# A change to a kernel

A Trainium2 kernel in Tile. Each change is traced through the code before it is run; then its result is given, and at the end why.

## The inputs

From the reference program:

~~~python
D_MODEL = 1024
BATCH = 1
SEQ = 512
DEPTH = 2
HEAD_DIM = 64
SB_HEADS = 4
MLA_HEADS = 4
RWKV_HEADS = 8
SB_WIDTH = SB_HEADS * HEAD_DIM
MLA_WIDTH = MLA_HEADS * HEAD_DIM
RWKV_WIDTH = RWKV_HEADS * HEAD_DIM
MIX_WIDTH = SB_WIDTH + MLA_WIDTH + RWKV_WIDTH
MLA_Q_LORA = 192
MLA_KV_LORA = 128
MLA_NOPE_DIM = 64
MLA_ROPE_DIM = 32
MLA_V_DIM = HEAD_DIM
ROPE_THETA = 10000.0
RWKV_DECAY_LORA = 64
RWKV_AAA_LORA = 64
RWKV_GATE_LORA = 128
RWKV_GN_EPS = 64e-5
SB_COLS = 3 * SB_WIDTH
MLA_COLS = MLA_Q_LORA + MLA_KV_LORA + MLA_ROPE_DIM
RWKV_COLS = 3 * RWKV_WIDTH + RWKV_DECAY_LORA + RWKV_AAA_LORA + RWKV_GATE_LORA
IN_COLS = SB_COLS + MLA_COLS + RWKV_COLS
D_FF = 2816
CONV_WIDTH = 3
Q_BLOCK = 128
LN_EPS = 1e-5
RMS_EPS = 1e-6
DEEPNORM_ALPHA = (2 * DEPTH) ** 0.25
DEEPNORM_BETA = (8 * DEPTH) ** -0.25
N_MIXERS = 2
N_LAYERS_A = (DEPTH + N_MIXERS - 1) // N_MIXERS
N_LAYERS_B = DEPTH // N_MIXERS
LRU_WIDTH = D_MODEL
LRU_HEADS = 4
CONV_WIDTH_2 = 4
LRU_C = 8.0
def setup_inputs(seed=0):
    out = dict(first_inputs(seed))
    for name, value in second_inputs(seed + 1).items():
        if name != "x":
            out[name + "_2"] = value
    return out
def setup_inputs(seed=0):
    import zlib
    import numpy as np
    out = dict(_drawn_inputs(seed))
    spreads = {}
    factors = {'mla_q_norm': 8.0,
     'mla_kv_norm': 8.0,
     'rwkv_w2': 8.0,
     'rwkv_a0': 7.211,
     'rwkv_k_k': 5.611,
     'rwkv_k_a': 4.78,
     'rwkv_gn_g': 8.0,
     'rwkv_gn_b': 8.0,
     'ffn_conv_b': 8.0,
     'norm_mix_g_2': 3.414,
     'lru_b_y_2': 8.0,
     'lru_b_in_2': 5.911,
     'lru_conv_b_2': 5.516,
     'lru_b_a_2': 8.0,
     'lru_b_x_2': 8.0,
     'lru_b_out_2': 22.199,
     'norm_ffn_g_2': 3.641,
     'pool_scale_2': 4.137}
    for name, (base, spread) in spreads.items():
        noise = np.random.default_rng([zlib.crc32(name.encode()), seed]).standard_normal(out[name].shape)
        drawn = base * np.exp(spread * noise) if base else spread * noise
        out[name] = __import__('jax').numpy.asarray(drawn.astype(out[name].dtype))
    for name, factor in factors.items():
        out[name] = (out[name] * factor).astype(out[name].dtype)
    return out
~~~

## The kernel

This version passes the check below. Parts that the changes do not touch are left out, as marked.

~~~python
import itertools
import math
from contextlib import ExitStack
import numpy as np
import concourse.bass as bass
import concourse.tile as tile
from concourse import mybir
F32 = mybir.dt.float32
F32R = mybir.dt.float32r
AF = mybir.ActivationFunctionType
ALU = mybir.AluOpType
AX = mybir.AxisListType
P = 128
S = 512
D = 1024
NK = D // P
DFF = 2816
NF1 = DFF // P
DFF2 = 4096
NF2 = DFF2 // P
# ... lines 21 to 27 stand in the diff
    if _PCOLS:
        return _PCOLS
    at = 0
    def add(name, n):
        nonlocal at
        _PCOLS[name] = (at, n)
        at += n
    for l in range(DEPTH):
        for n, c in (("mu", 14), ("w0", 4), ("a0", 4), ("kk", 4), ("ka", 4), ("rk", 4), ("gng", 4), ("gnb", 4),
                     ("ln1g", 8), ("ln1b", 8), ("cw", 66), ("cb", 22), ("ln2g", 8), ("ln2b", 8),
# ... lines 38 to 51 left out
def host_layout(i):
# ... lines 53 to 56 left out
    pc = _pcols()
    prm = np.zeros((P, pc["_total"][0]), f)
# ... lines 59 to 63 left out
    for l in range(DEPTH):
# ... lines 65 to 83 left out
        cols = [rw[:, 1536:1664], rw[:, 1664:1792]]
# ... lines 85 to 115 left out
    def bd(w):
        return w.reshape(4, 2, P, 256).transpose(0, 2, 1, 3)
    o["l_wax"] = np.ascontiguousarray(np.stack([bd(i["lru_w_a_2"][0]), bd(i["lru_w_x_2"][0])], 2))
    o["p_w"] = np.ascontiguousarray(bd(i["pool_w_2"][0]).reshape(2, 2, P, 2, 256).transpose(0, 2, 1, 3, 4))
    o["f_w1"] = np.stack([_blk(i["ffn_w1_2"][l]) for l in range(DEPTH)])
    o["f_w2"] = np.stack([_blk(i["ffn_w2_2"][l]) for l in range(DEPTH)])
    put("by", _cols(i["lru_b_y_2"][0]))
    put("bin", _cols(i["lru_b_in_2"][0]))
    put("cw2", np.concatenate([_cols(i["lru_conv_w_2"][0][t]) for t in range(4)], 1))
    put("cb2", _cols(i["lru_conv_b_2"][0]))
    put("ba", _cols(i["lru_b_a_2"][0].reshape(-1)))
    put("bx", _cols(i["lru_b_x_2"][0].reshape(-1)))
    put("lam", _cols(i["lru_lambda_2"][0]))
    put("bo", _cols(i["lru_b_out_2"][0]))
# ... lines 130 to 135 stand in the diff
    strict = (s64[:, None] < t64[None]).astype(f)
    incl = (s64[:, None] <= t64[None]).astype(f)
    ident = np.eye(P, dtype=f)
# ... lines 139 to 153 left out
    at = 0
# ... lines 155 to 178 left out
    o["con4"] = np.concatenate(bands + late + first, 1).astype(f)
# ... lines 180 to 184 left out
WINDOWS = (2, 4, 8, 16)
LNAT = ((1, 0), (1, 1), (1, 6))
LNLAG = 2
# ... lines 188 to 194 stand in the diff
        self.tc, self.nc, self.a, self.out, self.dbg = tc, tc.nc, a, out, dbg or {}
        ep = ctx.enter_context
        self.cp = ep(tc.tile_pool(name="cp", bufs=1))
        self.xp = ep(tc.tile_pool(name="xp", bufs=1))
        self.psp = ep(tc.tile_pool(name="psp", bufs=1, space=bass.MemoryType.PSUM))
        self.wp = ep(tc.tile_pool(name="wp", bufs=1))
        self.dp = ep(tc.tile_pool(name="dp", bufs=1, space=bass.MemoryType.DRAM))
        self.n = 0
    def nm(self, s):
        self.n += 1
        return f"{s}_{self.n}"
    def slot(self, name="t", shape=(P, S), dt=F32, tag=None, bufs=None):
        pool, dtag, dbufs = self.phase
        if tag == "xh":
            pool, bufs = self.xp, 16
        elif tag == "ho":
            pool, bufs = self.xp, 2
        elif tag is None:
            tag, bufs = dtag, dbufs
        else:
            bufs = bufs or self.tags[tag]
        return pool.tile(list(shape), dt, tag=tag, name=self.nm(name), bufs=bufs)
    def slotr(self, name="r", tag=None):
        return self.slot(name, dt=F32R, tag=tag)
    def ps(self, name="ps", shape=(P, S), tag="ps"):
        if tag == "ps":
            tag = next(self.cyc)
        tag = tag.rstrip("!")
        bufs = PSB[tag]
        return self.psp.tile(list(shape), F32, tag=tag, name=self.nm(name), bufs=bufs)
    def tiny(self, w, name="ty"):
        return self.cp.tile([P, w], F32, tag=f"ty{w}", name=self.nm(name), bufs=12)
    def tap(self, name, tiles):
        if name in self.dbg:
            ap = self.dbg[name]
            for k, t in enumerate(tiles):
                self.nc.sync.dma_start(ap[k], t)
    def tapx(self, name):
        if name in self.dbg:
            if self.x:
# ... lines 235 to 249 stand in the diff
        xh, xl = x
        nc = self.nc
        nc.tensor.matmul(out, hi[:, k, cols], xh, start=start, stop=False)
        nc.tensor.matmul(out, hi[:, k, cols], xl, start=False, stop=False)
        nc.tensor.matmul(out, lo[:, k, cols], xh, start=False, stop=stop)
    def split(self, t, tag=None):
        nc = self.nc
        hi, lo = self.slotr("xh", tag), self.slotr("xl", tag)
        nc.scalar.activation(hi, t, AF.Copy)
        nc.vector.tensor_tensor(lo, t, hi.bitcast(F32), op=ALU.subtract)
        return hi, lo
    def gemm(self, src, xs):
        ps = self.ps("g")
        nk = len(xs)
        for k0 in range(0, nk, 8):
            kn = min(8, nk - k0)
            w = self.wload(src[:, k0:k0 + kn], kn, P)
            for k in range(kn):
                self.mm3(ps, w, k, xs[k0 + k], k0 + k == 0, k0 + k == nk - 1)
        return ps
    def gemm_late(self, srcs, xs, n):
        ps = [self.ps("g") for _ in srcs]
# ... lines 272 to 278 left out
    def gemm2(self, w, xs):
        ps = [self.ps("g") for _ in w]
        for k in range(NK):
            for z in range(len(w)):
                self.mm3(ps[z], w[z], k, xs[k], k == 0, k == NK - 1)
        return ps
    def fold(self, y, g, tag="xh"):
        nc = self.nc
        hi, lo = self.slotr("fh", tag), self.slotr("fl", tag)
        nc.scalar.activation(hi, y, AF.Identity, scale=g)
        nc.vector.scalar_tensor_tensor(lo, y, g, hi.bitcast(F32), op0=ALU.mult, op1=ALU.subtract)
        return hi, lo
    def vecs(self, cols):
        v = self.cp.tile([P, 8, 4], F32, tag="vec", name=self.nm("vec"), bufs=8)
# ... lines 293 to 310 stand in the diff
            for z in range(nb):
                w.append((self.wload(srcs[z], NK, P, z == 2), self.raw))
                todo.extend((z, k, self.raw) for k in range(NK))
            small(NK * nb)
            for k in range(NK):
                while len(xs) < min(k + 3, NK):
                    next(feed)
                for z in range(2):
                    self.mm3(ps[z], w[z][0], k, xs[k], k == 0, k == NK - 1)
            for _ in feed:
                pass
            w2 = w[2]
        for z in range(2 if feed else 0, nb):
            w, raw = w2 if feed and z == 2 else (self.wload(srcs[z], NK, P), self.raw)
            last = NK if z >= 2 else NK - 1
            for k in range(NK):
                if k < last:
                    self.mm3(ps[z], w, k, xs[k], k == 0, k == NK - 1)
                if not feed:
                    todo.append((z, k, raw))
                    small(rate[z])
                for p in at:
                    if p == (z, k):
                        next(stats, None)
            if z == 0:
                w0 = w
            if z == 1 and not feed:
# ... lines 338 to 345 stand in the diff
        a, n = _pcols()[name]
        return self.prm_t[:, a + j:a + j + 1]
    def prms(self, name):
        a, n = _pcols()[name]
        return self.prm_t[:, a:a + n]
    def con(self, name):
        a, n = _CON[name]
        return self.con_t[:, a:a + n]
    def setup(self):
        nc, cp, a = self.nc, self.cp, self.a
        def xs():
            for k in range(NK):
                t = self.slot("x")
                nc.sync.dma_start(t, a["xT"][k])
# ... lines 360 to 363 left out
        self.xhl = self.splits(xs(), 0, "xh")
        self.xd = a["xT"]
        self.prm_t = cp.tile([P, _pcols()["_total"][0]], F32, name="prm_t")
        nc.sync.dma_start(self.prm_t, a["prm"])
        self.con_t = cp.tile([P, a["con"].shape[1]], F32, name="con_t")
# ... lines 369 to 403 left out
    def stats_add(self, y, mean=True, eng=None):
# ... lines 405 to 417 left out
    def unfold(self, ps, c, rws, tag=None):
        nc = self.nc
        t = self.slot("uf", tag=tag)
        nc.vector.tensor_tensor(t, ps, rws[0], op=ALU.mult)
        for j, r in enumerate(rws[1:]):
            nc.vector.scalar_tensor_tensor(t, r, c[:, j:j + 1], t, op0=ALU.mult, op1=ALU.add)
        n = len(rws) - 1
        nc.scalar.activation(t, t, AF.Identity, bias=c[:, n:n + 1])
        return t
    def row_copy(self, r):
        t = self.slot("rowc")
        self.nc.scalar.activation(t, r, AF.Copy)
        return t
# ... lines 431 to 437 left out
    def rows(self, stat, n, tag="ps"):
        ps = self.ps("row", tag=tag)
        for b in range(4):
            self.nc.tensor.matmul(ps[:, b * P:(b + 1) * P], stat[:, b:b + 1].to_broadcast([P, P]), self.ident,
                                  start=True, stop=True)
        return ps
    def stats_end(self, width, eps, mean=True, tags=("av", "ps")):
        for _ in self.stats_steps(width, eps, mean, tags):
            pass
        return self.ra, self.rb
    def stats_steps(self, width, eps, mean=True, tags=("av", "ps")):
        nc = self.nc
        ps = self.ps("st", tag=tags[0])
# ... lines 451 to 459 left out
        if mean:
# ... lines 461 to 465 left out
            nc.vector.tensor_tensor(v2, v, mm, op=ALU.subtract)
            v = v2
        r = self.tiny(4)
        nc.gpsimd.tensor_tensor(r, v, self.mhalf[:, 0:4], op=ALU.pow)
        if mean:
# ... lines 471 to 479 stand in the diff
        w = self.cp.tile([P, 3, 8], F32, name="wsum")
        for j, (p, q) in enumerate(((g, g), (g, b), (b, b))):
            nc.vector.tensor_tensor(w[:, j], p, q, op=ALU.mult)
        cw = self.tiny(4, "cw")
        nc.vector.tensor_reduce(cw[:, 0:3], w, axis=AX.X, op=ALU.add)
        pc = self.ps("wc")
        nc.tensor.matmul(pc[:, 0:3], self.one1.to_broadcast([P, P]), cw[:, 0:3], start=True, stop=True)
        self.wc = self.cp.tile([P, 3], F32, name="wc")
        for j, (p, q) in enumerate(((1.0, 0.0), (2.0, 0.0), (1.0, 1e-6))):
            nc.vector.tensor_scalar(self.wc[:, j:j + 1], pc[:, j:j + 1], p / D, q, op0=ALU.mult, op1=ALU.add)
        self.sw = None
# ... lines 491 to 503 left out
    def double_steps(self):
        nc = self.nc
        V, T, G = nc.vector, nc.tensor, nc.gpsimd
        ps = self.ps("st", tag="av")
        for j, t in enumerate([self.s1, self.s2] + self.sw):
            for b in range(4):
                T.matmul(ps[:, 4 * j + b:4 * j + b + 1], t[:, b * P:(b + 1) * P], self.one1, start=True, stop=True)
                if b % 2:
                    yield
        s1, s2, sa, sb, sd = (ps[:, 4 * j:4 * j + 4] for j in range(5))
        m, v, mm, r, n, rr, r1, n1, t1, t2, q = (self.tiny(4) for _ in range(11))
        V.tensor_scalar(m, s1, 1.0 / D, None, op0=ALU.mult)
        V.tensor_scalar(v, s2, 1.0 / D, 1e-5, op0=ALU.mult, op1=ALU.add)
        V.tensor_tensor(mm, m, m, op=ALU.mult)
        V.tensor_tensor(v, v, mm, op=ALU.subtract)
        G.tensor_tensor(r, v, self.mhalf[:, 0:4], op=ALU.pow)
        V.scalar_tensor_tensor(n, m, -1.0, r, op0=ALU.mult, op1=ALU.mult)
        V.tensor_tensor(t1, r, sa, op=ALU.mult)
        V.scalar_tensor_tensor(t1, sd, 2.0, t1, op0=ALU.mult, op1=ALU.add)
        V.tensor_tensor(t2, n, sb, op=ALU.mult)
        V.scalar_tensor_tensor(t1, t2, 2.0, t1, op0=ALU.mult, op1=ALU.add)
        V.tensor_tensor(t1, t1, r, op=ALU.mult)
        V.tensor_scalar(t2, n, self.wc[:, 0:1], self.wc[:, 1:2], op0=ALU.mult, op1=ALU.add)
        V.tensor_tensor(t2, t2, n, op=ALU.mult)
        V.scalar_tensor_tensor(q, t1, 1.0 / D, t2, op0=ALU.mult, op1=ALU.add)
        V.tensor_scalar(q, q, self.wc[:, 2:3], None, op0=ALU.add)
        G.tensor_tensor(rr, q, self.mhalf[:, 0:4], op=ALU.pow)
        V.tensor_tensor(r1, r, rr, op=ALU.mult)
        V.tensor_tensor(n1, n, rr, op=ALU.mult)
        yield
        self.ra = self.row_copy(self.rows(r, 4, "av"))
        self.rb = self.row_copy(self.rows(n, 4, "ps!"))
        yield
        self.rr = self.row_copy(self.rows(rr, 4, "ps!"))
        yield
# ... lines 539 to 545 stand in the diff
        for k in range(NK):
            t = self.slot("ln")
            nc.vector.tensor_tensor(t, ys[k], self.ra, op=ALU.mult)
            nc.gpsimd.tensor_tensor(t, t, self.rb, op=ALU.add)
            xk = self.slot("x")
            nc.scalar.activation(xk, t, AF.Identity, scale=self.prm(g, k), bias=self.prm(b, k))
            yield xk
    def split_hi(self, t, tag=None):
        hi = self.slotr("xh", tag)
        self.nc.scalar.activation(hi, t, AF.Copy)
        return hi
    def split_lo(self, t, hi, tag=None):
        lo = self.slotr("xl", tag)
        self.nc.vector.tensor_tensor(lo, t, hi.bitcast(F32), op=ALU.subtract)
        return hi, lo
    def splits(self, gen, lag, tag=None):
        q, out = [], []
        for t in gen:
            q.append((t, self.split_hi(t, tag)))
            if len(q) > lag:
                out.append(self.split_lo(*q.pop(0), tag))
        for e in q:
            out.append(self.split_lo(*e, tag))
        return out
    def layer_norm(self, ys, g, b):
        xs = []
        def cols():
# ... lines 573 to 579 stand in the diff
        self.xd = xd
    def residual(self, src, xs, gcol, tag, first=(), more=None, alpha=ALPHA, ahead=1):
        self.stats_begin()
        ys, fx = [], []
        xin = [self.xin(m) for m in range(ahead)]
        for m in range(NK):
            if m + ahead < NK:
# ... lines 587 to 596 stand in the diff
        self.ys, self.fx = ys, fx
    def rms_norm(self, gcol, scol):
        nc = self.nc
        for k in range(NK):
            t = self.slot("rm")
            nc.vector.tensor_tensor(t, self.x[k], self.ra, op=ALU.mult)
# ... lines 603 to 608 stand in the diff
        if i == 0:
            e = self.cp.tile([P, 8], F32, name="lam_e")
            A.activation(e, self.prms("lam"), AF.Abs)
            A.activation(e, e, AF.Exp, scale=-1.0)
            A.activation(e, e, AF.Ln, bias=1.0)
            n = self.cp.tile([P, 8], F32, name="lam_n")
            V.tensor_scalar(n, self.prms("lam"), -1.0, 0.0, op0=ALU.mult, op1=ALU.max)
            V.tensor_tensor(n, n, e, op=ALU.add)
            self.pl4 = self.cp.tile([P, 8], F32, name="pl4")
# ... lines 618 to 633 stand in the diff
        for h, (s, g) in enumerate(((1, "nmg"), (4, "nfg"))):
            nc.vector.scalar_tensor_tensor(gm[:, 8 * h:8 * h + 8], mod[:, 8 * s:8 * s + 8], 1.0,
                                           self.prms(f"{g}{i}"), op0=ALU.add, op1=ALU.mult)
        self.mods.append((mod, gm))
    def shift_mix(self, ps, l, j, tag, bufs=None):
        nc = self.nc
        t = self.slot("mix", tag=tag, bufs=bufs)
        nc.scalar.activation(t, ps, AF.Identity, scale=self.omu[:, 14 * l + j:14 * l + j + 1])
        nc.vector.scalar_tensor_tensor(t[:, 1:], ps[:, 0:S - 1], self.prm(f"mu{l}", j), t[:, 1:],
                                       op0=ALU.mult, op1=ALU.add)
        return t
    def pre_tile(self, n, shape=(P, S), bufs=1):
        return self.slot(n, shape, tag="p")
    def rwkv_pre(self, l, hp, r, k, v, st):
        nc = self.nc
        V, A, G, T = nc.vector, nc.scalar, nc.gpsimd, nc.tensor
# ... lines 650 to 657 left out
        pa = self.ps("pa", tag="rw")
        T.matmul(pa, wt[64:128, 0], st["wd"][64:128, :], start=True, stop=True)
        a = pt_("a")
        A.activation(a, pa, AF.Tanh, scale=0.5, bias=self.wah[:, 8 * l + 4 + hp:8 * l + 5 + hp])
        V.tensor_scalar(cs, cs, 0.5, 0.5, op0=ALU.mult, op1=ALU.add)
        V.tensor_tensor_scan(cs, self.rst, cs, 0.0, op0=ALU.mult, op1=ALU.add)
# ... lines 664 to 670 left out
        V.tensor_tensor(km, km, k, op=ALU.mult)
# ... lines 672 to 691 left out
        pc = p3[:, :, 63:64].to_broadcast([P, 8, 64])
# ... lines 693 to 698 left out
        be = a
        V.scalar_tensor_tensor(be, a, 1.0, kraw, op0=ALU.add, op1=ALU.mult)
        V.tensor_tensor(be, be, pi, op=ALU.mult)
        beh = pt_("beh")
        V.tensor_tensor(c3(beh), c3(be), pc, op=ALU.mult)
        ka = pi
        V.tensor_tensor(ka, km, pi, op=ALU.mult)
        kah = km
        V.tensor_tensor(c3(kah), c3(ka), pc, op=ALU.mult)
# ... lines 708 to 722 left out
        nb = self.slot("nb", (P, 4, 2, 64), tag="grp")
        V.tensor_tensor(nb, pbe, nq.unsqueeze(3).to_broadcast([P, 4, 2, 64]), op=ALU.mult)
# ... lines 725 to 733 left out
        V.tensor_tensor(bv, v, pb, op=ALU.mult)
        AD = [self.slot("AD", (P, 2, 4, 64), tag="grp") for _ in range(2)]
        Bm, Em = pt_("B", (P, 2, 4, 64)), pt_("E", (P, 2, 4, 64))
        for j in range(2):
            yield
            rows = slice(64 * j, 64 * j + 64)
# ... lines 740 to 774 left out
        V = nc.vector
# ... lines 776 to 808 left out
    def rwkv_join(self, s, d2, n):
        nc = self.nc
        V, A, T = nc.vector, nc.scalar, nc.tensor
# ... lines 812 to 826 left out
        pg = self.ps("pg", (P, 2, 4, 32), tag="rw")
# ... lines 828 to 845 left out
    def rwkv_post(self, l, hp, s, st, put):
        nc = self.nc
        V, A, T, G = nc.vector, nc.scalar, nc.tensor, nc.gpsimd
# ... lines 849 to 857 left out
        rt, M, N, y3 = rtm[:, 0], rtm[:, 1], s["N0"], s["EV"]
        G.tensor_tensor(M, s["pc"].unsqueeze(2).to_broadcast([P, 8, 64]),
                        self.con("i2").unsqueeze(1).to_broadcast([P, 8, 64]), op=ALU.mult)
# ... lines 861 to 887 left out
        py = self.ps("py", (P, 8, 64), tag="rw")
# ... lines 889 to 903 left out
        m, mm, v, rs, nm = (self.tiny(8) for _ in range(5))
        V.tensor_scalar(m, pstf[:, 0:8], 1.0 / 64, None, op0=ALU.mult)
        V.tensor_scalar(v, pstf[:, 8:16], 1.0 / 64, 64e-5, op0=ALU.mult, op1=ALU.add)
        V.tensor_tensor(mm, m, m, op=ALU.mult)
        V.tensor_tensor(v, v, mm, op=ALU.subtract)
# ... lines 909 to 919 left out
        V.tensor_tensor(y, y, pra, op=ALU.mult)
        V.tensor_tensor(y, y, prb, op=ALU.add)
# ... lines 922 to 924 left out
        pg = self.ps("pgate", tag="rw")
        T.matmul(pg, s["wt"][:, 1], st["gd"], start=True, stop=True)
        V.tensor_tensor(y2, y2, pg, op=ALU.mult)
# ... lines 928 to 930 left out
        A, T, V = nc.scalar, nc.tensor, nc.vector
# ... lines 932 to 959 left out
        V, A, T = nc.vector, nc.scalar, nc.tensor
# ... lines 961 to 977 left out
    def mla_rows(self, qts, kts, qb):
        nc = self.nc
        V, A, T = nc.vector, nc.scalar, nc.tensor
# ... lines 981 to 983 left out
        for j in range(2):
# ... lines 985 to 989 left out
            nb = self.tiny(1)
# ... lines 991 to 1016 left out
    def blocks(self, todo):
        w = self.wload(todo[0][0], NK, P)
        for i, (src, then) in enumerate(todo):
            ps = self.ps("g")
            for k in range(NK):
                self.mm3(ps, w, k, self.xhl[k], k == 0, k == NK - 1)
                if k == 3 and i + 1 < len(todo):
                    w1 = self.wload(todo[i + 1][0], NK, P)
# ... lines 1025 to 1029 left out
    def mixer(self, l):
        nc, a = self.nc, self.a
        V, A, T = nc.vector, nc.scalar, nc.tensor
# ... lines 1033 to 1036 left out
        mix, mixf = [None] * 8, {}
# ... lines 1038 to 1052 left out
        def post(hp, d2, put):
            yield from self.rwkv_join(self.sts[hp], d2, hp % 2)
            yield from self.rwkv_post(l, hp, self.sts[hp], self.st, put)
        kr, vr = [one(f"kr{q}") for q in range(2)], []
        def keys():
            vt = [one(f"vr{q}") for q in range(2)]
            for kv in range(2):
                w2 = [self.wload(a["w_inv"][l, kv, q], 4, 256) for q in range(2)]
                for bp in range(2):
                    ps = self.ps("kv")
                    for b in range(2):
                        bs = slice((2 * bp + b) * P, (2 * bp + b + 1) * P)
                        o = ps[:, b * 256:(b + 1) * 256]
                        for k in range(NK):
                            wh, wl = w2[k // 4]
                            xh, xl = self.xhl[k]
# ... lines 1069 to 1177 left out
        todo = [take(hp, q) for hp in (0, 1) for q in range(3)]
# ... lines 1179 to 1185 left out
        more = [take(hp, q) for hp in (2, 3) for q in range(3)]
        n0 = len(todo) - 3
        for _ in self.blocks(todo[:n0]):
# ... lines 1189 to 1201 left out
        for _ in range(F[2]):
# ... lines 1203 to 1211 left out
        for _ in fill:
# ... lines 1213 to 1215 left out
        yd = self.dp.tile([NK, P, S], F32, tag="xd", name=self.nm("yd"), bufs=2)
# ... lines 1217 to 1231 left out
        for _ in range(F[7]):
# ... lines 1233 to 1236 left out
        for _ in proj:
            pass
        for k in (6, 7):
            mix[k] = self.split(mixf[k], "xh")
        return mix
    def run_until(self, gen, done):
        while not done():
            next(gen)
    def ffn1(self, l, mix):
        nc, a = self.nc, self.a
        V, A = nc.vector, nc.scalar
        last = l == DEPTH - 1
        src = [a["w_o"][l, m][:, 4:8] for m in range(NK)]
        mix = [mix[k] for k in ORDER[4:]]
# ... lines 1251 to 1272 stand in the diff
                                   op1=ALU.add)
            V.scalar_tensor_tensor(t[:, 2:], pa[:, 0:S - 2], self.prm(f"cw{l}", f), t[:, 2:], op0=ALU.mult,
                                   op1=ALU.add)
            A.activation(t, t, AF.Gelu)
# ... lines 1277 to 1289 stand in the diff
        for _ in gen:
# ... lines 1291 to 1299 stand in the diff
        for z, f in enumerate((self.win0, self.win1)):
            f(l + 1, self.unfold(pf[z], c[:, z], rws))
        self.handed = self.st
# ... lines 1303 to 1309 left out
    def gelu_branch(self, ps, m):
        nc = self.nc
        V, A = nc.vector, nc.scalar
        u = self.slot("gy")
        A.activation(u, ps, AF.Identity, bias=self.prm("by", m))
# ... lines 1315 to 1317 left out
        V.tensor_tensor(q, q, u, op=ALU.mult)
        A.activation(q, q, AF.Tanh)
        V.scalar_tensor_tensor(u, q, 1.0, u, op0=ALU.add, op1=ALU.mult)
        return u
    def lru(self, fold):
        nc, a = self.nc, self.a
        V, A, T, G = nc.vector, nc.scalar, nc.tensor, nc.gpsimd
        l = DEPTH - 1
# ... lines 1326 to 1333 stand in the diff
        V.tensor_scalar(bah, self.prms("ba"), 0.5, None, op0=ALU.mult)
# ... lines 1335 to 1342 stand in the diff
        self.x, h, hi, self.hl = [], [], [], []
        t, u = {}, {}
        for i in range(NK + 4):
            if i < NK:
                t[i] = self.slot("ln")
                V.tensor_tensor(t[i], self.ys[i], self.ra, op=ALU.mult)
                G.tensor_tensor(t[i], t[i], self.rb, op=ALU.add)
            k = i - 1
            if 0 <= k < NK:
                self.x.append(self.slot("x"))
                A.activation(self.x[k], t[k], AF.Identity, scale=self.prm(f"ln2g{l}", k), bias=self.prm(f"ln2b{l}", k))
# ... lines 1354 to 1369 left out
        us, xr, xh = {}, {}, {}
# ... lines 1371 to 1395 left out
        def gates(hd, w):
            for m in range(2):
                k0 = 2 * hd + m
                for z, g, b in ((0, gr, bah), (1, gi, bxh)):
                    ps = self.ps("gate")
                    hi, lo = (t[:, 2 * z:2 * z + 2] for t in w)
# ... lines 1402 to 1452 left out
        ps = block(w.pop(0), self.hl)
# ... lines 1454 to 1458 left out
        ps = block(w.pop(0), self.hl)
# ... lines 1460 to 1518 left out
        self.fx = []
# ... lines 1520 to 1535 left out
    def pool_group(self, g):
        nc, a = self.nc, self.a
        T, A = nc.tensor, nc.scalar
        mod = self.mods[1][0]
        hi, lo = self.wload(a["p_w"][g // 2][:, g % 2], 2, 256)
        raw = self.raw
        zs = []
        for h in range(2):
            ps = self.ps("z", (P, 2, 256))
            for b in range(2):
                ts = slice((2 * h + b) * P, (2 * h + b + 1) * P)
                for k in range(2):
                    xh, xl = self.pfx[2 * g + k]
                    T.matmul(ps[:, b], xh[:, ts], hi[:, k], start=k == 0, stop=False)
                    T.matmul(ps[:, b], xl[:, ts], hi[:, k], start=False, stop=False)
                    T.matmul(ps[:, b], xh[:, ts], lo[:, k], start=False, stop=k == 1)
            zs.append(ps)
        ps = self.ps("sw", (P, 256))
        for k in range(2):
            T.matmul(ps, mod[:, 2 * g + k:2 * g + k + 1].to_broadcast([P, P]), raw[:, k], start=k == 0, stop=k == 1)
        sw = self.slot("sw", (P, 256))
        A.activation(sw, ps, AF.Copy)
        if g < 3:
            for h in range(2):
                t = self.slot("z", (P, 2, 256))
                A.activation(t, zs[h], AF.Copy)
                zs[h] = t
        self.pz.append((zs, sw))
    def pool_consts(self):
        nc, a = self.nc, self.a
        n = P + 16
        w = self.cp.tile([P, 64], F32, name="pw1")
        nc.sync.dma_start(w, a["con4"][:, 8 * n:8 * n + 64])
        self.pw1 = [w[:, 16 * g:16 * g + 16] for g in range(4)]
        self.bands = []
        for j in range(4):
            t, r = self.slot("band", (P, 2, n)), self.slot("band", (P, 2, n), F32R)
            nc.sync.dma_start(t, a["con4"][:, 2 * j * n:(2 * j + 2) * n].rearrange("p (j t) -> p j t", t=n))
            nc.gpsimd.tensor_copy(r, t)
            self.bands += [r[:, 0], r[:, 1]]
    def pool_mix(self, mod, gm):
        nc, a = self.nc, self.a
        V, A, T, G = nc.vector, nc.scalar, nc.tensor, nc.gpsimd
        ps2 = self.cp.tile([P, 8], F32, name="ps2")
        V.tensor_tensor(ps2, mod[:, 16:24], self.prms("psc"), op=ALU.mult)
        for g, w in enumerate(WINDOWS):
# ... lines 1582 to 1586 left out
        V.tensor_scalar(v, pst[:, 0:4], 1.0 / D, 1e-6, op0=ALU.mult, op1=ALU.add)
# ... lines 1588 to 1591 left out
        def scaled(g):
            zs, sw = self.pz[g]
            zr[g] = []
            for h in range(2):
# ... lines 1596 to 1599 left out
                hi, lo = (self.slot("zr", (P, 2, 256), F32R) for _ in range(2))
# ... lines 1601 to 1614 left out
        def update(g, m, ps):
# ... lines 1616 to 1626 left out
            if self.s2 is None:
# ... lines 1628 to 1636 left out
            for m in range(2):
                update(g, m, ps[m])
                yield
    def ffn2(self, i):
# ... lines 1641 to 1654 stand in the diff
        self.stats_begin()
        for g in range(2):
            hid = []
            for f in range(16 * g, 16 * g + 16):
                if f < nf:
                    ps = self.unfold(pf[f], c[:, f], rws)
                elif f == nf:
                    p2 = self.gemm2(w23, hl)
                    ps = p2[0]
                elif f == nf + 1:
                    ps = p2[1]
                else:
                    ps = self.gemm(a["f_w1"][i, f], hl)
# ... lines 1668 to 1672 left out
            for m in range(NK):
# ... lines 1674 to 1677 left out
                if g == 1:
                    self.stats_add(x, mean=False)
                    if i == 0:
# ... lines 1681 to 1683 left out
                        self.pfx.append(self.fold(x, self.mods[1][1][:, m:m + 1], "xh"))
# ... lines 1685 to 1688 left out
    def pool(self, ctx, name, n, tag="s", cyc=("ps", "rw", "at", "ps", "rw", "at", "rw")):
        self.cyc = itertools.cycle(cyc)
        self.tags = {}
        self.phase = (ctx.enter_context(self.tc.tile_pool(name=name, bufs=1)), tag, n)
# ... lines 1693 to 1699 stand in the diff
                if l == 0:
                    self.setup()
                mix = self.mixer(l)
            with ExitStack() as c:
                self.pool(c, f"ff{l}", NSLOT)
                fold = self.ffn1(l, mix)
                if l == DEPTH - 1:
                    self.second(fold)
    def second(self, fold):
        nc, a = self.nc, self.a
        V, A = nc.vector, nc.scalar
        for i in range(DEPTH):
            mod, gm = self.mods[i]
            if i == 0:
                self.lru(fold)
                self.tap("mx_0", self.x)
            else:
                self.fx = []
            self.ffn2(i)
            self.tap(f"ff_{i}", self.x)
        ra, _ = self.stats_end(float(D), 1e-6, mean=False)
        for k in range(NK):
            t = self.slot("fin")
            V.scalar_tensor_tensor(t, self.x[k], self.prm("fng", k), ra, op0=ALU.mult, op1=ALU.mult)
# ... lines 1724 to 1743 left out
~~~

## The check

Each version is built for the chip and then run in the instruction-level simulator with its race detector on. The run must end, and the outputs must be finite and agree with the reference within bounds. A version can fail by a data race, a semaphore race, a deadlock, NaN or inf, wrong values, a read of memory that it has not written, or a refusal by the build. The simulator fills memory that was never written with NaN and refuses most reads of bytes that still belong to an earlier tile. Tile gives a tile its slot at its first write; tiles of one tag take their slots in the order in which the code first writes them, while other ready work may be reordered; a deadlock over slots is found when the kernel is built.

## Change 1, to the kernel above

~~~diff
--- before.py
+++ after.py
@@ -21,7 +21,9 @@
 DEPTH = 2
 ALPHA = (2 * DEPTH) ** 0.25
 CDEC = math.exp(-0.5)
-NSLOT = 53
+UPLAG = 2
+EARLY = dict(w=0, s=0, c=0, x=0, r=0, m=0, t=0, l=0, p=0)
+NSLOT = 47
 BIG = 1e30
 _PCOLS = {}
 def _pcols():
@@ -130,6 +132,9 @@
     put("psc", _cols(i["pool_scale_2"][0]))
     put("fng", _cols(i["final_norm_g_2"]))
     o["prm"] = prm
+    blocks = [o["w_in"][1][0:2], *o["w_up"][1][0:2], o["l_win"][0:4], o["f_w1"][0][0:2], o["f_w1"][1][0:3]]
+    o["wT"] = np.concatenate(blocks).transpose(0, 3, 2, 1).reshape(-1, P, D)
+    o["rows"] = np.stack([i["ln2_g"][0], i["ln2_b"][0], i["ln1_g"][1], i["ln1_b"][1]]).reshape(4, 1, D)
     p = np.arange(P)
     s64 = p % 64
     t64 = np.arange(64)
@@ -188,7 +193,7 @@
 LAT = [(1, k) for k in range(8)] + [(2, 0), (2, 1), (2, 1), (2, 5), (3, 1), (3, 3)]
 ORDER = (0, 1, 4, 5, 2, 6, 7, 3)
 PSB = dict(ps=2, rw=3, at=2, av=1)
-_NAMES = ["xT", "prm", "con", "con2", "con3", "con4", "w_in", "w_inv", "small", "w_o", "w_up", "w_dn", "w_mod", "c", "l_wy",
+_NAMES = ["xT", "prm", "con", "con2", "con3", "con4", "w_in", "w_inv", "small", "w_o", "w_up", "w_dn", "w_mod", "c", "wT", "rows", "l_wy",
           "l_win", "l_wout", "l_wax", "p_w", "f_w1", "f_w2"]
 class K:
     def __init__(self, ctx, tc, a, out, dbg=None):
@@ -235,15 +240,19 @@
                 return self.tap(name, self.x)
             for k in range(NK):
                 self.nc.sync.dma_start(self.dbg[name][k], self.xd[k])
+    def early(self, name):
+        return self.tc.high_priority(offset=EARLY[name])
     def wload(self, src, kk, cols, spare=False):
         nc = self.nc
         raw = self.raw = self.wp.tile([P, kk, cols], F32, tag="raw", name=self.nm("raw"), bufs=3)
-        nc.sync.dma_start(raw, src)
+        with self.early("w"):
+            nc.sync.dma_start(raw, src)
         pool, n = (self.phase[0], 1) if spare else (self.wp, 2)
         hi = pool.tile([P, kk, cols], F32R, tag="whi", name=self.nm("whi"), bufs=n)
         lo = pool.tile([P, kk, cols], F32R, tag="wlo", name=self.nm("wlo"), bufs=n)
-        nc.scalar.activation(hi, raw, AF.Copy)
-        nc.vector.tensor_tensor(lo, raw, hi.bitcast(F32), op=ALU.subtract)
+        with self.early("s"):
+            nc.scalar.activation(hi, raw, AF.Copy)
+            nc.vector.tensor_tensor(lo, raw, hi.bitcast(F32), op=ALU.subtract)
         return hi, lo
     def mm3(self, out, w, k, x, start, stop, cols=slice(0, P)):
         hi, lo = w
@@ -293,18 +302,39 @@
         for j in range(4):
             self.nc.vector.tensor_copy(v[:, :, j], cols[min(j, len(cols) - 1)])
         return v
+    def row(self, v):
+        d = self.dp.tile([8, P], F32, tag="vrow", name=self.nm("vrow"), bufs=8)
+        self.nc.sync.dma_start(d.rearrange("k p -> p k"), v)
+        return d.rearrange("(o k) p -> o (k p)", o=1)
+    def dots(self, z0, n, rows):
+        nc = self.nc
+        c = self.dot[z0] = self.cp.tile([P, n, 4], F32, name=f"dot{z0}")
+        rt = []
+        for r in rows:
+            rt.append(self.slot("cr", (P, D), tag="cr", bufs=3))
+            nc.sync.dma_start(rt[-1], r.to_broadcast([P, D]))
+        for z in range(n):
+            raw, o = (self.slot("rawm", (P, D), tag="rawm", bufs=3) for _ in range(2))
+            nc.sync.dma_start(raw, self.a["wT"][z0 + z])
+            for j, r in enumerate(rt):
+                nc.vector.scalar_tensor_tensor(raw if j == len(rt) - 1 else o, raw, 1.0, r, op0=ALU.mult, op1=ALU.mult,
+                                               accum_out=c[:, z, j:j + 1])
+                yield
     def gemm_fold(self, srcs, xs, vec, stats, at=LNAT, rate=(1, 0, 1, 1), feed=None):
         nc = self.nc
         nb = len(srcs)
         ps = [self.ps("gf", tag=("rw", "rw", "rw", "at")[z]) for z in range(nb)]
-        pc = self.ps("gc", (P, nb, 4), tag="at")
+        own = vec is not None
+        if own:
+            pc = self.ps("gc", (P, nb, 4), tag="at")
         todo = []
         def small(n):
-            while n and todo:
-                z, k, raw = todo.pop(0)
-                nc.tensor.matmul(pc[:, z], raw[:, k], vec[:, k], start=z == k == 0,
-                                 stop=z == nb - 1 and k == NK - 1)
-                n -= 1
+            with self.early("c"):
+                while own and n and todo:
+                    z, k, raw = todo.pop(0)
+                    nc.tensor.matmul(pc[:, z], raw[:, k], vec[:, k], start=z == k == 0,
+                                     stop=z == nb - 1 and k == NK - 1)
+                    n -= 1
         if feed:
             next(feed)
             w = []
@@ -338,8 +368,10 @@
                 self.mm3(ps[0], w0, NK - 1, xs[NK - 1], False, True)
                 self.mm3(ps[1], w, NK - 1, xs[NK - 1], False, True)
         small(NK * nb)
-        c = self.cp.tile([P, nb, 4], F32, tag="gfc", name=self.nm("gfc"), bufs=2)
-        nc.scalar.activation(c, pc, AF.Copy)
+        c = None
+        if own:
+            c = self.cp.tile([P, nb, 4], F32, tag="gfc", name=self.nm("gfc"), bufs=2)
+            nc.scalar.activation(c, pc, AF.Copy)
         self.cyc = itertools.cycle(("ps", "ps", "at", "rw", "rw", "at", "rw"))
         return ps, c
     def prm(self, name, j=0):
@@ -471,9 +503,10 @@
             nm = self.tiny(4)
             nc.vector.scalar_tensor_tensor(nm, m, -1.0, r, op0=ALU.mult, op1=ALU.mult)
         yield
-        self.ra, self.rb = self.row_copy(self.rows(r, 4, tags[0])), None
-        if mean:
-            self.rb = self.row_copy(self.rows(nm, 4, tags[1]))
+        with self.early("t"):
+            self.ra, self.rb = self.row_copy(self.rows(r, 4, tags[0])), None
+            if mean:
+                self.rb = self.row_copy(self.rows(nm, 4, tags[1]))
     def weighted_sums(self):
         nc, l = self.nc, DEPTH - 1
         g, b = self.prms(f"ln2g{l}"), self.prms(f"ln2b{l}")
@@ -539,7 +572,8 @@
         self.rws = [self.row_copy(self.rows(r1, 4, "av")), self.row_copy(self.rows(n1, 4, "ps!")), self.rr]
     def xin(self, k, tag=None):
         t = self.slot("xin", tag=tag)
-        self.nc.sync.dma_start(t, self.xd[k])
+        with self.early("x"):
+            self.nc.sync.dma_start(t, self.xd[k])
         return t
     def ln_cols(self, ys, g, b):
         nc = self.nc
@@ -573,7 +607,8 @@
             for xk in self.ln_cols(ys, g, b):
                 xs.append(xk)
                 yield xk
-        self.xhl = self.splits(cols(), LNLAG, "xh")
+        with self.early("l"):
+            self.xhl = self.splits(cols(), LNLAG, "xh")
         xd = self.dp.tile([NK, P, S], F32, tag="xd", name=self.nm("xd"), bufs=2)
         for k, xk in enumerate(xs):
             self.nc.sync.dma_start(xd[k], xk)
@@ -587,10 +622,11 @@
                 xin.append(self.xin(m + ahead))
             ps = first[m] if m < len(first) else self.gemm(src[m], xs)
             y = self.slot("y")
-            self.nc.vector.scalar_tensor_tensor(y, xin[m], alpha, ps, op0=ALU.mult, op1=ALU.add)
+            with self.early("r"):
+                self.nc.vector.scalar_tensor_tensor(y, xin[m], alpha, ps, op0=ALU.mult, op1=ALU.add)
+                fx.append(self.fold(y, gcol(m), tag))
             self.stats_add(y, eng=self.nc.gpsimd if len(xs) < NK and m < NK - 1 else None)
             ys.append(y)
-            fx.append(self.fold(y, gcol(m), tag))
             if more:
                 more(m, y)
             yield
@@ -603,6 +639,8 @@
             h = self.slot("h")
             nc.scalar.activation(h, t, AF.Identity, scale=gcol(k), bias=scol(k))
             yield h
+    def dots_last(self):
+        yield from self.dots(12, 3, [self.row(self.mods[1][0][:, 24:32])])
     def modulation(self, i):
         nc = self.nc
         V, A = nc.vector, nc.scalar
@@ -618,16 +656,17 @@
             V.tensor_scalar(self.pl4, n, 4.0, None, op0=ALU.mult)
             self.nl8 = self.cp.tile([P, 8], F32, name="nl8")
             V.tensor_scalar(self.nl8, n, -8.0, None, op0=ALU.mult)
-        cr = self.slot("cr", (P, D), tag="cr", bufs=1)
-        raw = self.slot("rawm", (P, D), tag="rawm", bufs=2)
+        cr = self.slot("cr", (P, D), tag="cr", bufs=3)
+        raw = self.slot("rawm", (P, D), tag="rawm", bufs=3)
         nc.sync.dma_start(raw, self.a["c"].to_broadcast([P, D]))
         A.activation(cr, raw, AF.Sigmoid)
         V.tensor_tensor(cr, cr, raw, op=ALU.mult)
         mod = self.cp.tile([P, 48], F32, name=f"mod{i}")
         for j in range(48):
-            raw = self.slot("rawm", (P, D), tag="rawm", bufs=2)
-            nc.sync.dma_start(raw, self.a["w_mod"][i, j])
-            V.scalar_tensor_tensor(raw, raw, 1.0, cr, op0=ALU.mult, op1=ALU.mult, accum_out=mod[:, j:j + 1])
+            raw = self.slot("rawm", (P, D), tag="rawm", bufs=3)
+            with self.early("m"):
+                nc.sync.dma_start(raw, self.a["w_mod"][i, j])
+                V.scalar_tensor_tensor(raw, raw, 1.0, cr, op0=ALU.mult, op1=ALU.mult, accum_out=mod[:, j:j + 1])
             yield
         V.tensor_tensor(mod, mod, self.prms(f"bmod{i}"), op=ALU.add)
         gm = self.cp.tile([P, 16], F32, name=f"gmod{i}")
@@ -1251,22 +1290,28 @@
         first = self.gemm_late(src[0:2], mix, 3)
         for _ in self.residual(src, mix, lambda k: self.prm(f"ln1g{l}", k), None, first, alpha=1.0, ahead=1):
             pass
-        vec = self.vecs([self.prms(f"ln1g{l}"), self.prms(f"ln1b{l}")])
+        vec = None if last else self.vecs([self.prms(f"ln1g{l}"), self.prms(f"ln1b{l}")])
         pf, c = self.gemm_fold([a["w_up"][l, f, z] for f in range(2) for z in range(2)], self.fx, vec,
                                self.stats_steps(float(D), 1e-5))
+        c = self.dot[2] if last else c
         w1 = [self.wload(a["w_up"][l, 2, z], NK, P) for z in range(2)]
         rws = [self.ra, self.rb]
         self.layer_norm(self.ys, f"ln1g{l}", f"ln1b{l}")
-        hid = []
-        gen = self.modulation(l)
-        for f in range(NF1):
-            if f < 2:
-                pa, pg = (self.unfold(pf[2 * f + z], c[:, 2 * f + z], rws) for z in range(2))
-            elif f == 2:
-                pa, pg = self.gemm2(w1, self.xhl)
-            else:
-                pa = self.gemm(a["w_up"][l, f, 0], self.xhl)
-                pg = self.gemm(a["w_up"][l, f, 1], self.xhl)
+        hid, todo = [], []
+        rows = a["rows"]
+        if last:
+            mod, gm = self.mods[0]
+            fold, v1 = (self.cp.tile([P, 8], F32, name=n) for n in ("lnfold", "lnfold1"))
+            V.tensor_tensor(fold, self.prms(f"ln2g{l}"), gm[:, 0:8], op=ALU.mult)
+            V.tensor_tensor(v1, self.prms(f"ln2b{l}"), gm[:, 0:8], op=ALU.mult)
+            gen = itertools.chain(self.dots(6, 4, [self.row(v) for v in (fold, v1, mod[:, 0:8])]),
+                                  self.dots(10, 2, [self.row(mod[:, 24:32])]), self.modulation(l), self.dots_last())
+        else:
+            gen = itertools.chain(self.modulation(l), self.dots(0, 2, rows[0:2]), self.dots(2, 4, rows[2:4]))
+        def post(f, pa, pg):
+            with self.early("p"):
+                post_(f, pa, pg)
+        def post_(f, pa, pg):
             t = self.slot("cv")
             A.activation(t, pa, AF.Identity, scale=self.prm(f"cw{l}", 2 * NF1 + f), bias=self.prm(f"cb{l}", f))
             V.scalar_tensor_tensor(t[:, 1:], pa[:, 0:S - 1], self.prm(f"cw{l}", NF1 + f), t[:, 1:], op0=ALU.mult,
@@ -1277,13 +1322,26 @@
             h = self.slot("hd")
             V.tensor_tensor(h, t, pg, op=ALU.mult)
             hid.append(self.split(h))
-            next(gen, None)
-        fold, more = self.prms(f"ln2g{l}"), None
+            for _ in range(1 + f % 2):
+                next(gen, None)
+        for f in range(NF1):
+            if f < 2:
+                todo.append((f, None, None))
+                continue
+            if f == 2:
+                todo.append((f, *self.gemm2(w1, self.xhl)))
+            else:
+                todo.append((f, *(self.gemm(a["w_up"][l, f, z], self.xhl) for z in range(2))))
+            while len(todo) > (UPLAG if f < NF1 - 1 else 0):
+                g, pa, pg = todo.pop(0)
+                if g < 2:
+                    pa, pg = (self.unfold(pf[2 * g + z], c[:, 2 * g + z], rws) for z in range(2))
+                post(g, pa, pg)
+        more = None
         if last:
             more = self.weighted_sums()
-            mod, gm = self.mods[0]
-            fold = self.cp.tile([P, 8], F32, name="lnfold")
-            V.tensor_tensor(fold, self.prms(f"ln2g{l}"), gm[:, 0:8], op=ALU.mult)
+        else:
+            fold = self.prms(f"ln2g{l}")
         for _ in self.residual(a["w_dn"][l], hid, lambda k: fold[:, k:k + 1], "xh", (), more):
             for _ in range(4):
                 next(gen, None)
@@ -1291,9 +1349,9 @@
             pass
         if last:
             return fold
-        vec = self.vecs([self.prms(f"ln2g{l}"), self.prms(f"ln2b{l}")])
-        pf, c = self.gemm_fold([a["w_in"][l + 1, z] for z in range(2)], self.fx, vec,
+        pf, _ = self.gemm_fold([a["w_in"][l + 1, z] for z in range(2)], self.fx, None,
                                self.stats_steps(float(D), 1e-5))
+        c = self.dot[0]
         rws = [self.ra, self.rb]
         self.layer_norm(self.ys, f"ln2g{l}", f"ln2b{l}")
         self.st = {}
@@ -1326,8 +1384,6 @@
         mod, gm = self.mods[0]
         nf = 4
         small = lambda n: self.cp.tile([P, 8], F32, name=n)
-        v1 = small("lnfold1")
-        V.tensor_tensor(v1, self.prms(f"ln2b{l}"), gm[:, 0:8], op=ALU.mult)
         n2, n4, bah, bxh, gb, qm = (small(n) for n in ("n2", "n4", "bah", "bxh", "gb", "qm"))
         V.tensor_scalar(n2, self.pl4, 0.5, None, op0=ALU.mult)
         V.tensor_scalar(n4, self.pl4, -1.0, None, op0=ALU.mult)
@@ -1335,8 +1391,8 @@
         V.tensor_scalar(bxh, self.prms("bx"), 0.5, None, op0=ALU.mult)
         V.tensor_tensor(gb, mod[:, 16:24], self.prms("bo"), op=ALU.mult)
         V.tensor_scalar(qm, mod[:, 16:24], 0.25, None, op0=ALU.mult)
-        pf, c = self.gemm_fold([a["l_win"][m] for m in range(nf)], self.fx, self.vecs([fold, v1, mod[:, 0:8]]),
-                               self.double_steps(), LAT, (1, 0, 2, 2))
+        pf, _ = self.gemm_fold([a["l_win"][m] for m in range(nf)], self.fx, None, self.double_steps(), LAT)
+        c = self.dot[6]
         w = [self.wload(a["l_win"][m], NK, P) for m in range(nf, nf + 2)]
         for m in range(nf):
             V.tensor_tensor(c[:, m, 3:4], c[:, m, 2:3], self.prm("bin", m), op=ALU.add)
@@ -1641,14 +1697,14 @@
         nc, a = self.nc, self.a
         V, A = nc.vector, nc.scalar
         mod, gm = self.mods[i]
-        vec = self.vecs([mod[:, 24:32]])
+        c = self.dot[(10, 12)[i]]
         nf = 2 if i == 0 else 3
         srcs = [a["f_w1"][i, f] for f in range(nf)]
         stats = self.stats_steps(float(D), 1e-6, False)
         if i == 0:
-            pf, c = self.gemm_fold(srcs, self.fx, vec, stats, ((1, 0), (1, 5)))
+            pf, _ = self.gemm_fold(srcs, self.fx, None, stats, ((1, 0), (1, 5)))
         else:
-            pf, c = self.gemm_fold(srcs, self.fx, vec, stats, ((2, 0), (2, 5)), (2, 2, 1), self.pool_mix(mod, gm))
+            pf, _ = self.gemm_fold(srcs, self.fx, None, stats, ((2, 0), (2, 5)), feed=self.pool_mix(mod, gm))
         w23 = [self.wload(a["f_w1"][i, f], NK, P) for f in (nf, nf + 1)]
         hl = self.splits(self.rms_norm(lambda k: gm[:, 8 + k:9 + k], lambda k: mod[:, 24 + k:25 + k]), 2, "xh")
         rws = [self.ra]
@@ -1693,7 +1749,7 @@
     def build(self):
         nc, a = self.nc, self.a
         V, A = nc.vector, nc.scalar
-        self.mods = []
+        self.mods, self.dot = [], {}
         for l in range(DEPTH):
             with ExitStack() as c:
                 self.pool(c, f"mx{l}", 20, "grp", ("ps",))
~~~

### Trace

1. Hunks in order.
 - `NSLOT` goes 53 to 47. `UPLAG = 2` and an all-zero `EARLY` appear.
 - Host inputs `wT` and `rows` are added, and named in `_NAMES`.
 - `early()` wraps loads, splits, small matmuls, row copies, `xin`, folds, layer norm and modulation.
 - `row()` sends a [128,8] vector to a DRAM tile `vrow` (8 bufs).
 - `dots()` writes `self.dot[z0]` by DVE accumulation, tags `cr` (3) and `rawm` (3).
 - `gemm_fold` takes `vec=None`: no `pc` bank, no small matmuls.
 - `residual` folds before its statistics.
 - `modulation` moves to three buffers.
 - `ffn1` delays post-processing by two pairs and chains the `dots` generators.
 - `lru` and `ffn2` read `self.dot`; `build` creates the dict.

2. Are the `wT` indices right? `w_in[1][0:2]` gives 0,1. `*w_up[1][0:2]` gives two arrays of two blocks, 2..5, in order 2f+z. `l_win[0:4]` gives 6..9, `f_w1[0][0:2]` 10,11 and `f_w1[1][0:3]` 12..14. The calls are `dots(0,2)`, `(2,4)`, `(6,4)`, `(10,2)`, `(12,3)`. All match, and `srcs` in `ffn1` runs f outer, z inner, which is 2f+z.

3. Layout: block [z,p,k,col] transposed (0,3,2,1) is [z,col,k,p]; reshaped, a row per output column with element k*128+p. `row()` writes `d.rearrange("k p -> p k")` from v[p,k], so flat index k*128+p as well. `rows` holds a plain D vector, the same order provided `_cols` is the usual column layout; its body is not printed. The accumulated output lands with the output column on the partition, as the old `pc` did.

4. Columns: the old `vecs` filled all four columns, repeating the last; the new tile writes only j below `len(rt)`. Readers: `unfold` with rws of 2 reads columns 0 and 1, both written. `ffn2` has rws of 1 and reads column 0, written. For `lru` columns 0,1,2 are written, and `V.tensor_tensor(c[:, m, 3:4], c[:, m, 2:3], ...)` writes column 3 before use. No printed line reads an unwritten column.

5. Are the dots finished before use? `dot[0]` and `dot[2]` come from the l=0 chain, drained by `for _ in gen`; `dot[0]` is read after that and `dot[2]` in the next `ffn1`. For l=1, `dot[6]`, `[10]` and `[12]` are drained before `return fold`. `self.row(...)` for fold, v1 and mod 0 is called eagerly when the chain is made; fold and v1 are written just above, and `mods[0]` was appended at l=0. The mod 1 row sits inside `dots_last`, a generator whose body starts only after `modulation(1)` appended. Five `vrow` tiles fit eight buffers.

6. `dots` tiles: with three rows, `cr` takes 3 of 3; `raw` and `o` take 2 of 3 `rawm`. With one row `o` is never written, so it takes no slot. The next `cr` user waits for readers earlier in the program. `raw` as its own output happens only on the last j, after the others read it. The operands are SBUF fp32 with an immediate scalar and accumulator output, a form that modulation already has. Tile orders the DRAM write against the broadcast read. Whether `rows[0:2]` can be iterated is a builder matter that no line shows.

7. Space in the ff pool: `cr` +2x4096, `rawm` +1x4096 is 12288 bytes; the slots give back 6x2048 = 12288. The `dot` tiles hold 32+64+64+32+48 = 240 bytes, a little more with padding. `lnfold1` only moved. The total cannot be formed.

8. PSUM in the lagged loop. The cycle after `gemm_fold` is ps,ps,at,rw,rw,at,rw: 2+2+3, matching `PSB`, so each tile reuses the bank seven back. f=2: ps,ps; todo is 0,1,2, pop 0 frees two `rw` of pf. f=3: at,rw; one `at` is free since pf holds only pf[3] (`pc` is absent or already copied out), then pop 1 frees pf[2], pf[3]. f=4: rw,at fit; pop 2 frees both ps. f=5: rw,ps fit. Middle: the pair with tiles 2j,2j+1 finds everything up to 2j-5 posted and needs 2j-7 and 2j-6. At f=21 the limit is 0, so all three drain. `hid` keeps the order 0..21.

9. Do 47 slots suffice in `ffn1`? `split(h)` uses the default tag, so hid is 22x2 = 44. At f=21, 42 are held, plus cv and hd, plus two: 46. Then `residual` first writes xin0, xin1, y0: 47 exactly. Must y1..y6 exist before hid is freed? For l=0, tiles before `residual` number 2+38 = 40, 40 mod 7 = 5, so its eight outputs are at,rw,ps,ps,at,rw,rw,at. Only output 7 reuses a bank, that of output 0, freed by y0. Gemm 7 can therefore run with y1 pending, and its reads release hid. Weights live in `wp` and folds in `xh`, 16 slots, whose old contents end with the last up gemm. No cycle follows; the margin is zero but closed. The body of `stats_add` and the inner `add` of `weighted_sums` are not printed; y0 has freed xin0 for the next tile.

10. The same question in `ffn2`, i=0: 16x2 = 32 hid in group 1, 8 x, and after each two columns of `pool_group` one sw plus two z copies. That makes 43, 46, then 49 at the third group. The z copies may stay in PSUM: if the groups come after m=1, 3 and 5, g4,g5,z,z,sw,g6,g7 are seven tiles, so gemm 7 needs only the sw bank of m=3, already copied. hid is then released. The temporaries of `lru` and the update lines are left out, so exact demand there is open.

11. `gemm_fold` without `vec`: `small` does nothing because of `own`, `rate[z]` stays in range, and `at` ((2,0),(2,5)) is still met in the feed path at z=2. The removed raw readers only release `raw` sooner. No early context spans a yield, and every offset is 0. `v1` and `vec` in unseen lines of `lru` and `ffn2` cannot be checked. Moving `fold` before `stats_add` changes no value.

12. Weighing: the numeric path matches the old one, and bytes and banks balance. The riskiest access is y0 taking slot 47 of 47 in `residual`; it closes through the seven-bank cycle, which lets gemm 7 read hid. Remaining risk is a slot deadlock in `lru` or `ffn2`, or builder behaviour over iterating `rows`. The forecast is a pass.

Verdict before the run: it passes the check (chance of passing: 75 in 100).

### Result

The version deadlocked.

~~~text
DeadlockException: Deadlock detected!
Tile z_3528_17546 (needed by I-17547, InstActivation from kernel.py::1617) is waiting for a slot of tag 's' of pool 'ff1' (bufs=47); all of that tag's slots are held by band_3487_17346, band_3489_17350, band_3491_17354, band_3493_17358, s2_3517_17501, sw_3526_17542, x_3316_16400, x_3324_16463, x_3332_16526, x_3340_16589, x_3348_16652, x_3484_17339, x_3503_17426, x_3515_17497, xh_3355_16689, xh_3363_16728, xh_3371_16767, xh_3379_16806, xh_3387_16845, xh_3395_16884, xh_3403_16923, xh_3411_16962, xh_3419_17001, xh_3427_17040, xh_3435_17079, xh_3443_17118, xh_3451_17157, xh_3459_17196, xh_3467_172 [cut]
Tile whi_3579_17835 (needed by I-17837, InstActivation from kernel.py::254) is waiting for a slot of tag 'whi' of pool 'wp' (bufs=2); all of that tag's slots are held by whi_3554_17692, whi_3576_17805.
Tile g_3574_17802 (needed by I-17809, InstMatmult from kernel.py::261) is waiting for a slot of tag 'ps' of pool 'psp' (bufs=2); all of that tag's slots are held by g_3562_17731, z_3524_17526.
Tile raw_3599_17945 (needed by I-17946, InstDMACopy from kernel.py::249) is waiting for a slot of tag 'raw' of pool 'wp' (bufs=3); all of that tag's slots are held by raw_3578_17833, raw_3586_17873, raw_3596_17915.
If the tiles on a line above must be live at the same time, raise bufs= for their tag or give some of them another tag.
  line 1795, in kernel: with tile.TileContext(nc) as tc:
~~~

## Trying a fix

The first line of the message has `z_3528` waiting on tag `s`, bufs=47; its holder list is cut. Step 10 raised this place but counted neither bands nor `s2`. In the second half of `ffn2(0)` the split hidden tiles likely hold 16x2 = 32 slots, `x` 8, the rounded bands 4 and `s2` 1: 45. `pool_group` adds `sw_3526` and, likely, `z_3527`: 47, so the second copy finds none. Its PSUM source `z_3524` then blocks `g_3574`, and the weight queues behind it, so later gemms cannot release the hidden tiles. `NSLOT = 47` set this off. Six z copies, four bands and the update temporaries need room elsewhere. The change's own `cr` and `rawm` buffers are idle once `dots_last` is drained; using them keeps 47 slots and the space balance.

~~~diff
--- before.py
+++ after.py
@@ -1613,8 +1613,8 @@
         A.activation(sw, ps, AF.Copy)
         if g < 3:
+            t = self.slot("z", (P, 2, 2, 256), tag="cr", bufs=3)
             for h in range(2):
-                t = self.slot("z", (P, 2, 256))
-                A.activation(t, zs[h], AF.Copy)
-                zs[h] = t
+                A.activation(t[:, h], zs[h], AF.Copy)
+                zs[h] = t[:, h]
         self.pz.append((zs, sw))
     def pool_consts(self):
@@ -1626,8 +1626,10 @@
         self.bands = []
         for j in range(4):
-            t, r = self.slot("band", (P, 2, n)), self.slot("band", (P, 2, n), F32R)
+            t, q = self.slot("band", (P, 2, n)), 2 * (j % 2)
+            if q == 0:
+                r = self.slot("band", (P, 4, n), F32R, tag="rawm", bufs=3)
             nc.sync.dma_start(t, a["con4"][:, 2 * j * n:(2 * j + 2) * n].rearrange("p (j t) -> p j t", t=n))
-            nc.gpsimd.tensor_copy(r, t)
-            self.bands += [r[:, 0], r[:, 1]]
+            nc.gpsimd.tensor_copy(r[:, q:q + 2], t)
+            self.bands += [r[:, q], r[:, q + 1]]
     def pool_mix(self, mod, gm):
         nc, a = self.nc, self.a
~~~

Three z pairs of 4096 bytes fill the three `cr` slots, and two band tiles of 2304 bytes fit `rawm`, so no pool grows. Tag `s` then holds 32 + 8 + 1, at most three `sw` before the last gemm, and likely two update temporaries: 46. Four band staging tiles come before any `sw` and also fit. Left-out users of `zs` and `self.bands` now get views of packed tiles, and slot demand in `pool_mix` is not visible; both risks look small. Chance of passing: 83 in 100.

The patched version passed the check.

The pass confirms that packed z copies and bands in `cr` and `rawm` end the deadlock with `NSLOT = 47`; the patched version was not run on a chip. It cures the fault for the check. Neither move was tested alone. Each packed slot now waits for all its halves' readers. The update temporaries did not "need room elsewhere": they stay in `s`, as does `sw`. Their count and the split count guess at left-out lines.

## Why change 1 failed

A first write needs a free slot, and the tiles of one tag get theirs in code order. The rule comes from the check's description, and the message shows it at work. Before the change, `NSLOT = 53` protected the same lines: it left room for the first group's copies, so their PSUM banks were freed and the gemms behind them could go on.

On a chip. The build stops while the instructions are being ordered, so no program exists and nothing reaches a chip.

The trace in hindsight. Step 10 went wrong. Its "43, 46, then 49" starts from 32 + 8 and omits the four tiles that `pool_consts` keeps through `self.slot("band", (P, 2, n), F32R)`, plus `s2`. `self.bands` outlives the loop and uses the default tag, as the printed method shows; its call and the users of `self.bands` are left out. With them the first group already reaches 48.

The step then excused its own overflow with "The z copies may stay in PSUM", looking only at the third group. It did not ask what an uncopied z from the first group does to the gemms behind it. Its conclusion "hid is then released" was therefore false.

Step 7's "6x2048 = 12288" balances bytes, but shows nothing about whether 47 slots suffice. Step 9's "47 exactly" leaves out statistics tiles, so its zero margin was not established; the message does not report that place, and the patched version passed with it unchanged. Step 12 named it as the riskiest access, while keeping `ffn2` only as a remaining risk.

To carry over. When a change shrinks a shared tag's buffer count, recount every phase using that tag, including long-lived tiles made by helpers with the default tag. Where the count exceeds the slots, follow what the first blocked write keeps held, such as the PSUM bank it reads, and the later first writes of the same tag that wait behind it. The wait is harmless only if a slot is freed without any of them.
